# A change to a kernel

A Trainium2 kernel in Tile. Each change is traced through the code before it is run; then its result is given, and at the end why.

## The inputs

From the reference program:

~~~python
D_MODEL = 1024
BATCH = 1
SEQ = 256
DEPTH = 2
CTX_LEN = 256
GRID_W = 64
ATTN_HEADS = 8
ATTN_KV_HEADS = 2
HEAD_DIM = 64
WINDOW = 128
WBLOCK = 128
ROPE_THETA = 10000.0
HG_HEADS = 4
HG_DK = 128
HG_DV = 128
HG_CHUNK = 64
N_EXPERTS = 16
EXPERT_FF = 1024
CAPACITY_FACTOR = 2
N_MOD = 6
LN_EPS = 1e-6
DEEPNORM_ALPHA = (2 * DEPTH) ** 0.25
DEEPNORM_BETA = (8 * DEPTH) ** -0.25
ATTN_Q_DIM = ATTN_HEADS * HEAD_DIM
ATTN_KV_DIM = ATTN_KV_HEADS * HEAD_DIM
HG_K_DIM = HG_HEADS * HG_DK
HG_V_DIM = HG_HEADS * HG_DV
IN_SIZES = (ATTN_Q_DIM, ATTN_KV_DIM, ATTN_KV_DIM, HG_K_DIM, HG_K_DIM, HG_K_DIM, HG_V_DIM, HG_V_DIM, D_MODEL, D_MODEL)
IN_DIM = sum(IN_SIZES)
kernel_name = 'hybrid_swa_hgrn2_ecmoe_diffusion_block'
_drawn_inputs = setup_inputs
def setup_inputs(seed: int = 0) -> dict:
    key = jax.random.key(seed)
    ks = jax.random.split(key, 24)
    f32 = jnp.float32
    def nrm(k, shape, scale):
        return jax.random.normal(k, shape, f32) * scale
    D = D_MODEL
    return {
        'x': nrm(ks[0], (BATCH, SEQ, D), 1.0),
        'c': nrm(ks[1], (BATCH, D), 1.0),
        'ctx': nrm(ks[2], (BATCH, CTX_LEN, D), 1.0),
        'c_ctx': nrm(ks[3], (D,), 1.0),
        'w_mod': nrm(ks[4], (DEPTH, D, N_MOD * D), D ** -0.5),
        'b_mod': nrm(ks[5], (DEPTH, N_MOD * D), 0.02),
        'w_in': nrm(ks[6], (DEPTH, D, IN_DIM), D ** -0.5),
        'attn_sink': nrm(ks[7], (DEPTH, ATTN_HEADS), 1.0),
        'hgrn_lb_fw': nrm(ks[8], (DEPTH, HG_K_DIM), 0.5),
        'hgrn_lb_bw': nrm(ks[9], (DEPTH, HG_K_DIM), 0.5),
        'hgrn_norm_g': 1.0 + nrm(ks[10], (DEPTH, HG_V_DIM), 0.02),
        'w_branch_attn': nrm(ks[11], (DEPTH, ATTN_Q_DIM, D), DEEPNORM_BETA * ATTN_Q_DIM ** -0.5),
        'w_branch_hgrn': nrm(ks[12], (DEPTH, HG_V_DIM, D), DEEPNORM_BETA * HG_V_DIM ** -0.5),
        'w_out': nrm(ks[13], (DEPTH, D, D), DEEPNORM_BETA * D ** -0.5),
        'w_router': nrm(ks[14], (DEPTH, D, N_EXPERTS), D ** -0.5),
        'w_gate': nrm(ks[15], (DEPTH, N_EXPERTS, D, EXPERT_FF), D ** -0.5),
        'w_up': nrm(ks[16], (DEPTH, N_EXPERTS, D, EXPERT_FF), D ** -0.5),
        'w_down': nrm(ks[17], (DEPTH, N_EXPERTS, EXPERT_FF, D), DEEPNORM_BETA * EXPERT_FF ** -0.5),
        'ln_g': 1.0 + nrm(ks[18], (DEPTH, 2, D), 0.02),
        'ln_b': nrm(ks[19], (DEPTH, 2, D), 0.02),
    }
def setup_inputs(seed=0):
    import zlib
    import numpy as np
    out = dict(_drawn_inputs(seed))
    spreads = {}
    factors = {'ctx': 10.899,
     'b_mod': 4.84,
     'attn_sink': 48.417,
     'hgrn_lb_fw': 22.03,
     'hgrn_lb_bw': 8.0,
     'hgrn_norm_g': 34.956}
    for name, (base, spread) in spreads.items():
        noise = np.random.default_rng([zlib.crc32(name.encode()), seed]).standard_normal(out[name].shape)
        drawn = base * np.exp(spread * noise) if base else spread * noise
        out[name] = jnp.asarray(drawn.astype(out[name].dtype))
    for name, factor in factors.items():
        out[name] = (out[name] * factor).astype(out[name].dtype)
    return out
~~~

## The kernel

This version passes the check below. Parts that the changes do not touch are left out, as marked.

~~~python
import itertools
import math
from contextlib import ExitStack
import numpy as np
import concourse.bass as bass
import concourse.tile as tile
from concourse import mybir
from concourse._compat import with_exitstack
F32 = mybir.dt.float32
F32R = mybir.dt.float32r
I32 = mybir.dt.int32
AF = mybir.ActivationFunctionType
ALU = mybir.AluOpType
AX = mybir.AxisListType
PSUM = bass.MemoryType.PSUM
D = 1024
KT = D // 128
DEPTH = 2
HEADS = 8
DH = 64
NE = 16
CAP = 32
FF = 1024
HH = 4
IN_DIM = 5376
EPS = 1e-6
ALPHA = (2 * DEPTH) ** 0.25
O_QA, O_KA, O_VA, O_QH, O_ZF, O_ZB, O_IH, O_GH, O_GA, O_GB = (
    0, 512, 640, 768, 1280, 1792, 2304, 2816, 3328, 4352)
C_ID, C_ROT, C_COS, C_SIN, C_WM, C_TRI, C_ONE, C_IOTA, C_SEL, C_SUM, C_END = (
    0, 128, 256, 512, 768, 1024, 1152, 1280, 1312, 1408, 1424)
NEG = -1.0e30
PRI = 100
CH = 150
SPOTS = 24
LATE = (8, 4)
BURST = (1, 5)
WMP = 12
AHEAD = (2, 7)
EARLY = ((7,),(7,))
def _shape_tables():
    cst = np.zeros((128, C_END), np.float32)
    cst[:, C_ID:C_ID + 128] = np.eye(128)
    rot = np.zeros((128, 128), np.float32)
    for m in range(128):
        if m % 32 < 16:
            rot[m + 16, m] = -1.0
        else:
            rot[m - 16, m] = 1.0
    cst[:, C_ROT:C_ROT + 128] = rot
    t = np.arange(256)
    inv = (np.float32(10000.0) ** (-np.arange(16, dtype=np.float32) / np.float32(16))).astype(np.float32)
    for p in range(128):
        d = p % 64
        pos = (t // 64 if d < 32 else t % 64).astype(np.float32)
        ang = (pos * inv[d % 16]).astype(np.float32)
        cst[p, C_COS:C_COS + 256] = np.cos(ang)
        cst[p, C_SIN:C_SIN + 256] = np.sin(ang)
    p, j = np.arange(128)[:, None], np.arange(128)[None, :]
    cst[:, C_WM:C_WM + 128] = np.where(j <= p, 0.0, NEG)
    cst[:, C_WM + 128:C_WM + 256] = np.where(j >= p, 0.0, NEG)
    cst[:, C_TRI:C_TRI + 128] = (p < j)
    cst[:, C_ONE:C_ONE + 128] = 1.0
    cst[:, C_IOTA:C_IOTA + 32] = np.arange(1, 33)[None, :]
    msk = np.zeros((128, 6, 32), np.int32)
    s, u = (np.arange(128) % 32)[:, None], np.arange(32)[None, :]
    for i, m in enumerate((0, 1, 2, 4, 8, 16)):
        if m == 0:
            msk[:, i] = (s == u)
        else:
            msk[:, i] = ((s // (2 * m)) == (u // (2 * m))) & ((s // m) % 2 != (u // m) % 2)
    for j in range(3):
        cst[:, C_SEL + 32 * j:C_SEL + 32 * j + 32] = (np.arange(32) % 2 == j - 1) if j else 1.0
    for e in range(NE):
        cst[np.arange(128) % 32 == e, C_SUM + e] = 1.0
    return cst, msk.reshape(128, 6 * 32)
def _dram(t, offset, pattern):
    return bass.AP(tensor=t.tensor, offset=t.offset + offset, ap=pattern)
def _view(t, offset, pattern):
    return bass.AP(tensor=t.tensor, offset=t.offset + offset, ap=[list(t.ap[0])] + pattern)
def pairs(v, k):
    return v[:, 256 * (k // 2) + k % 2:256 * (k // 2) + 256:2]
class HL:
    def __init__(self, hi, lo):
        self.hi, self.lo = hi, lo
    def __getitem__(self, k):
        return HL(self.hi[k], self.lo[k])
@with_exitstack
def tile_kernel(ctx, tc, x, c, ctx_in, c_ctx, w_mod, b_mod, w_in, attn_sink, lb_fw, lb_bw, norm_g,
# ... lines 90 to 92 left out
    def pool(stack, name, bufs=1, **kw):
        return stack.enter_context(tc.tile_pool(name=name, bufs=bufs, reuse_waits="tile", **kw))
    P = pool(ctx, "P")
    T = pool(ctx, "T")
    PS = ctx.enter_context(tc.tile_pool(name="PS", bufs=1, space=PSUM))
    def ps(tag, bufs):
        return PS.tile([128, 512], F32, name=tag, tag=tag, bufs=bufs)
    def acc():
        return ps("acc", 2)
    def tr():
        return ps("tr", 1)
    def hsb():
        return ps("hs", 1)
    def ob():
        return ps("o", 1)
    def mdb():
        return ps("md", 1)
    turn = [0]
    def tr3():
        turn[0] += 1
        return (tr, hsb, mdb)[turn[0] % 3]()
    def scb():
        return ps("sc", 2)
    def t2(name, tag="t2", bufs=2):
        return T.tile([128, 512], F32, name=name, tag=tag, bufs=bufs)
    def te(name):
        return t2(name, "te", 2)
    def tp(name):
        return t2(name, "tp", 1)
    def in_order(chain, ins):
        if chain:
            tc.add_manual_dep(ins.ins, chain[0].ins.name,
                              mybir.DependencyInfo(mybir.DependencyClass.NoSync, mybir.DependencyReason.DATA),
                              reason="order")
        chain[:] = [ins]
    def mm3(p, a, b, start, stop, **kw):
        mm(p, a.hi, b.hi, start=start, stop=False, **kw)
        mm(p, a.hi, b.lo, start=False, stop=False, **kw)
        mm(p, a.lo, b.hi, start=False, stop=stop, **kw)
    first = []
# ... lines 133 to 135 left out
    cst = P.tile([128, C_END], F32, name="cst")
    in_order(first, nc.sync.dma_start(cst[:, :128], cst_d[:, :128]))
    ident = cst[:, C_ID:C_ID + 128]
    nhalf = P.tile([128, 8], F32, name="nhalf")
    nc.gpsimd.memset(nhalf, -0.5)
    neg = P.tile([128, 1], F32, name="neg")
# ... lines 142 to 144 left out
    ccol = P.tile([128, 16], F32, name="ccol")
    nc.vector.tensor_copy(ccol, pt[:, :16])
    scol = P.tile([128, KT, 32], F32, name="scol")
    nc.gpsimd.memset(scol, 0.0)
    sg = P.tile([128, 16], F32, name="sg")
# ... lines 150 to 152 left out
    msk = P.tile([128, 6, 32], I32, name="msk")
    nc.gpsimd.dma_start(msk.rearrange("p b c -> p (b c)"), msk_d)
    sink = P.tile([128, DEPTH, HEADS], F32, name="sink")
# ... lines 156 to 161 left out
    cols = P.tile([128, 24], F32, name="cols")
    nc.vector.tensor_copy(cols, pt[:, :24])
    ng = cols[:, 16:24]
    lbc = P.tile([128, 2, HH], F32, name="lbc")
    olb = P.tile([128, 2, HH], F32, name="olb")
    lt = P.tile([128, 4, 2, HH], F32, name="lt")
# ... lines 168 to 179 left out
    MT = {l: P.tile([128, 12, 4, 2], F32, name=f"modT{l}") for l in range(DEPTH)}
    BM = P.tile([128, DEPTH, 12, 4], F32, name="bmod")
# ... lines 182 to 194 left out
    def mod_cols(l, pm, a, q0, dq, ns):
        nc.vector.tensor_copy(a, pm[:, 0:256])
        pt = mdb()
        for m in range(2):
            nc.tensor.transpose(pt[:, 128 * m:128 * m + 128], pairs(a, m) if q0 in (6, 8) else a[:, 128 * m:128 * m + 128], ident)
        pv = pt[:, 0:256].rearrange("p (m q j r) -> p q j m r", m=2, q=2, j=2)
        for s in range(ns):
            for q in range(2):
                nc.vector.tensor_tensor(MT[l][:, q0 + dq * q, :, s].rearrange("p (j m) -> p j m", j=2), pv[:, q, :, :, s],
                                        BM[:, l, q0 + dq * q].rearrange("p (j m) -> p j m", j=2), op=ALU.add)
    def mod_first(M0, g):
        pm = mdb()
        for k in range(0, KT, 2):
            w = M0.tile([128, 2, 2, 256], F32, name="wmod", bufs=8)
            for a in range(2):
                in_order(first, nc.sync.dma_start(w[:, :, a], _dram(w_mod, k * 128 * 6 * D + a * D + 256 * g,
                                                                    [[6 * D, 128], [128 * 6 * D, 2], [1, 256]])))
            for kk in range(2):
                for j in range(4):
                    mm(pm[32 * j:32 * j + 32, 0:128], scol[:, k + kk, :], w[:, kk, j // 2, 128 * (j % 2):128 * (j % 2) + 128],
                       start=(k + kk == 0), stop=(k + kk == KT - 1))
        a = t2("row")[:, 0:128]
        nc.vector.tensor_copy(a, pm[:, 0:128])
        pt = mdb()
        nc.tensor.transpose(pt[:, 0:128], a, ident)
        pv = pt[:, 0:128].rearrange("p (q b r) -> p q b r", q=2, b=2)
        m = 2 * (g % 2)
        for s in range(2):
            nc.vector.tensor_tensor(MT[0][:, g // 2:4:2, m:m + 2, s], pv[:, :, :, s], BM[:, 0, g // 2:4:2, m:m + 2], op=ALU.add)
    def mod_steps(l, q0, ns):
        state = {}
        def load(k, md):
            w = md.tile([128, 1024], F32, name="wmod", tag="wmod", bufs=2)
            ins = nc.sync.dma_start(w, _dram(w_mod, l * D * 6 * D + k * 128 * 6 * D + 512 * q0, [[6 * D, 128], [1, 1024]]))
            if first:
                in_order(first[:], ins)
            state[k] = w
        def work(k, md):
            if k == 0:
                state["p"] = mdb()
            pm, w = state["p"], state.pop(k)
            for j in range(4):
                mm(pm[32 * j:32 * j + 32, 0:256], scol[:, k, :], w[:, 256 * j:256 * j + 256],
                   start=(k == 0), stop=(k == KT - 1))
            if k < KT - 1:
                return
            mod_cols(l, pm, md.tile([128, 256], F32, name="mrow", tag="mrow", bufs=1), q0, 1, ns)
        return [(lambda md, k=k: load(k, md), lambda md, k=k: work(k, md)) for k in range(KT)]
    def mcol(l, sec, k, s):
        return MT[l][:, 2 * sec + k // 4, k % 4, s:s + 1]
    def bcast_rows(l, sec, dst, S, after=()):
        for s in range(S):
            for h in range(2):
                p = tr3()
                for m in range(4):
                    ins = nc.tensor.transpose(p[:, 128 * m:128 * m + 128],
                                              MT[l][:, 2 * sec + h, m, s:s + 1].to_broadcast([128, 128]), ident)
                    if after:
                        in_order(list(after), ins)
                nc.scalar.copy(dst[:, s, 512 * h:512 * h + 512], p)
    pows = []
    def ln_stats(src, n, seq=None):
        st = T.tile([128, 2, 6], F32, name="st", tag="st" + n, bufs=2)
        mv = T.tile([128, 3], F32, name="mv", tag="mv" + n, bufs=3)
        for h in range(2):
            ins = nc.vector.bn_stats(st[:, h], src[:, 512 * h:512 * h + 512])
            if seq is not None:
                in_order(seq, ins)
        return ln_scale(st, mv, seq)
    def ln_scale(st, mv, seq=None):
        ins = nc.vector.bn_aggr(mv[:, 0:2], st)
        if seq is not None:
            in_order(seq, ins)
        ins = nc.vector.tensor_scalar(mv[:, 2:3], mv[:, 1:2], EPS, None, op0=ALU.add)
        if seq is not None:
            in_order(seq, ins)
        pows.append(nc.gpsimd.tensor_tensor(mv[:, 2:3], mv[:, 2:3], nhalf[:, 0:1], op=ALU.pow))
        return mv[:, 0:1], mv[:, 2:3]
    def ln_plain(dst, src, act=False, both=False, seq=None):
        mu, r = ln_stats(src, "p", seq)
        if both:
            nc.vector.tensor_scalar(dst[:, 0:512], src[:, 0:512], mu, r, op0=ALU.subtract, op1=ALU.mult)
            dst, src = dst[:, 512:], src[:, 512:]
        if act:
            m = T.tile([128, 1], F32, name="mr", tag="mr", bufs=2)
            nc.gpsimd.tensor_tensor(m, mu, r, op=ALU.mult)
            pows.append(nc.gpsimd.tensor_tensor(m, m, neg, op=ALU.mult))
            nc.scalar.activation(dst, src, AF.Identity, bias=m, scale=r)
        else:
            nc.vector.tensor_scalar(dst, src, mu, r, op0=ALU.subtract, op1=ALU.mult)
    def ln_params(l, i, dst, after=None):
        for d, src in zip(dst, (ln_g, ln_b)):
            if after:
                in_order(after, nc.sync.dma_start(d, _dram(src, (2 * l + i) * D, [[0, 128], [1, D]])))
            else:
                nc.gpsimd.dma_start(d, _dram(src, (2 * l + i) * D, [[0, 128], [1, D]]))
    def ln_affine(dst, src, lnp, share=False):
        mu, r = ln_stats(src, "a")
        nc.vector.scalar_tensor_tensor(dst, src, mu, lnp[0], op0=ALU.subtract, op1=ALU.mult)
        if share:
            nc.scalar.mul(dst, dst, r)
            nc.gpsimd.tensor_add(dst, dst, lnp[1])
        else:
            nc.vector.scalar_tensor_tensor(dst, dst, r, lnp[1], op0=ALU.mult, op1=ALU.add)
    def transposed(xh, s, k, sink_fn, p):
        for j in range(2):
            for i in range(2):
                nc.tensor.transpose(p[:, 256 * j + 128 * i:256 * j + 128 * i + 128],
                                    xh(2 * s + i)[:, 128 * (k + j):128 * (k + j) + 128], ident)
        for j in range(2):
            sink_fn(k + j, p[:, 256 * j:256 * j + 256], j)
    def modulate(eng, o, i, l, sec_sh, sec_sc, k, s):
        if eng:
            nc.vector.tensor_scalar(o, i, mcol(l, sec_sc, k, s), mcol(l, sec_sh, k, s), op0=ALU.mult, op1=ALU.add)
        else:
            nc.scalar.activation(o, i, AF.Identity, bias=mcol(l, sec_sh, k, s), scale=mcol(l, sec_sc, k, s))
    def to_uT(l, uT, xh, streams, banks=None, ks=range(0, KT, 2)):
        for k in ks:
            for s in streams:
                u = te("u")
                def sink_fn(kk, p, j):
                    modulate(j, u[:, 256 * j:256 * j + 256], p, l, 0, 1, kk, s)
                transposed(xh, s, k, sink_fn, banks[(k // 2 + 2 * s) % 4]() if banks else (tr, hsb, scb, scb, ob, acc)[(k + s) % 6]())
                d = uT[:, k:k + 2, 256 * s:256 * s + 256]
                uv = u.rearrange("p (a b) -> p a b", a=2)
                cast[:] = [nc.scalar.copy(d.hi, uv)]
                sub = nc.vector.tensor_sub(d.lo, uv, d.hi)
        return sub
    XX = []
    ready = []
    cast = []
    sX, sZ = ExitStack(), ExitStack()
    def new_X():
        for i, v in enumerate((x, ctx_in)):
            XP = pool(sX if i else ctx, f"X{i}", side="right")
            xt = XP.tile([128, 2, D], F32, name=f"X{i}")
            nc.gpsimd.dma_start(xt, _dram(v, 0, [[D, 128], [128 * D, 2], [1, D]]))
            XX.extend(xt[:, j, :] for j in range(2))
        return XX
    def xh_first(s0):
        L = pool(s0, "L0")
        xh0 = L.tile([128, 4, D], F32, name="xh0")
        for t in range(4):
            xi = L.tile([128, D], F32, name="xi", bufs=4)
            nc.scalar.dma_start(xi, (x if t < 2 else ctx_in)[0, 128 * (t % 2):128 * (t % 2) + 128, :])
            ln_plain(xh0[:, t, :], xi)
        return lambda t: xh0[:, t, :]
    def front(l, fillers, X=None, finish=None):
        last = l == DEPTH - 1
        S = 1 if last else 2
        NT = 2 * S
        TQ = 128 * NT
        wbase = l * D * IN_DIM
        st = ExitStack()
        HLp = pool(st, f"HL{l}")
        RW = pool(st, f"RW{l}")
        WM = pool(st, f"WM{l}")
        sU, sC = ExitStack(), ExitStack()
        def raw(name):
            return RW.tile([128, 2048], F32, name=name, tag="raw", bufs=3 if last else 2)
# ... lines 355 to 360 left out
        def filler(f):
            if f:
                f[0](WM)
                behind.append(f[1])
            if len(behind) > 0 or not f and behind:
                behind.pop(0)(WM)
        def fill():
            todo[0] += 1
            for _ in range(BURST[1] if last and todo[0] == BURST[0] else 0):
                filler(fillers.pop(0))
                todo[1] += 1
            while fillers and todo[1] * SPOTS < (todo[0] - 2) * nfill:
                filler(fillers.pop(0))
                todo[1] += 1
        H = pool(st, f"H{l}")
        U = pool(sU, f"U{l}")
        attnT = H.tile([128, 4, TQ], F32, name="attnT", tag="attnT")
        hgT = H.tile([128, 4, TQ], F32, name="hgT")
        qT = H.tile([128, 4, TQ], F32, name="qT", tag="qT")
        uT = HL(*(U.tile([128, KT, 512], F32R, name="uT" + n) for n in "hl"))
        def split(w, k, Z=None, busy=None, held=None):
            n = w.shape[1]
            hi = (Z or HLp).tile([128, 2048], F32R, name="wh", tag="wh", bufs=2)[:, :n]
            lo = (Z or HLp).tile([128, 2048], F32R, name="wl", tag="wl", bufs=2)[:, :n]
            for i in range(2):
                r = slice(n // 2 * i, n // 2 * i + n // 2)
                ins = nc.scalar.copy(hi[:, r], w[:, r])
                if held:
                    in_order([held], ins)
            busy = busy or ((nc.vector, None), (nc.gpsimd, None))
            n //= len(busy)
            for i, (eng, after) in enumerate(busy):
                r = slice(n * i, n * i + n)
                ins = eng.tensor_sub(lo[:, r], w[:, r], hi[:, r])
                if after:
                    in_order([after], ins)
            return HL(*(v.rearrange("p (k n) -> p k n", k=k) for v in (hi, lo)))
        def cols_tile(*segs, busy=None, held=None):
            fill()
            w = raw("win")
            wv = w.rearrange("p (k n) -> p k n", k=KT)
            o = 0
            for off, n in segs:
                ins = nc.sync.dma_start(wv[:, :, o:o + n], _dram(w_in, wbase + off, [[IN_DIM, 128], [128 * IN_DIM, KT], [1, n]]))
                in_order(first if l == 0 and not chained else first[:], ins)
                o += n
            return split(w, KT, None, busy, held)
        def fm(w, j, n, p=None, ks=range(KT)):
            p = acc() if p is None else p
            for k in ks:
                mm3(p[:, :n], w[:, k, 128 * j:128 * j + 128], uT[:, k, 0:n], k == 0, k == KT - 1)
            return p
        def hg_q(h, w, j, p=None):
            p = p or fm(w, j, TQ)
            q = C.tile([128, TQ], F32, name="qraw", bufs=2)
            sgt = t2("sgt")
            nc.scalar.activation(sgt[:, :TQ], p[:, :TQ], AF.Sigmoid)
            nc.vector.tensor_mul(q, p[:, :TQ], sgt[:, :TQ])
            return q
        def hg_z(h, d, w, j, K, F, p=None):
            p = p or fm(w, j, 512)
            nc.scalar.activation(F[:, d], p, AF.Sigmoid)
            nc.scalar.activation(K[:, d], p, AF.Sigmoid, scale=-1.0)
            if l > 0:
                dd = 1 - d
                nc.vector.tensor_scalar(F[:, d], F[:, d], olb[:, dd, h:h + 1], lbc[:, dd, h:h + 1],
                                        op0=ALU.mult, op1=ALU.add)
                nc.vector.tensor_scalar(K[:, d], K[:, d], olb[:, dd, h:h + 1], None, op0=ALU.mult)
        def hg_chain(h, q, K, F):
            Q = C.tile([128, 2, TQ], F32, name="Q")
            Dg = C.tile([128, NT, 32], F32, name="Dg")
            AT = C.tile([128, NT, 128], F32, name="AT", bufs=2)
            A1 = C.tile([128, S, 2, 128], F32, name="A1")
            A2 = C.tile([128, 2, 256], F32, name="A2")
            def mask(i):
                return msk[:, i, None, :].to_broadcast([128, NT, 32])
            def sums(Pr, sel, p, start, stop):
                pr = Pr.rearrange("p (t b u) -> p b t u", b=4, u=32)
                for b in range(4):
                    mm(p[32 * b:32 * b + 32, 0:32 * NT].rearrange("p (t u) -> p t u", u=32),
                       cst[:, C_SEL + 32 * sel:C_SEL + 32 * sel + 32], pr[:, b], start=start, stop=stop)
            def take(i, p):
                pv = p[:, :32 * NT].rearrange("p (t u) -> p t u", u=32)
                if i == 0:
                    nc.vector.tensor_tensor(Dg, pv, mask(0), op=ALU.mult)
                else:
                    nc.vector.copy_predicated(Dg, mask(i), pv)
# ... lines 448 to 455 left out
            def update(m):
                f, nf = Fm[0], 512 // m
                if m < 128:
# ... lines 459 to 463 left out
                    fn = C.tile([128, 2, nf // 2], F32, name=f"F{2 * m}")
# ... lines 465 to 485 left out
            for i, m in ((3, 4), (4, 8), (5, 16)):
                KM = tp("KM")[:, :TQ]
# ... lines 488 to 540 left out
        def hg_out(h, A, ihv):
# ... lines 542 to 552 left out
            hg = C.tile([128, TQ], F32, name="hg")
            nc.scalar.activation(hg, p[:, :TQ], AF.Square)
            r = T.tile([128, 4], F32, name="hr", tag="hr", bufs=2)[:, :NT]
# ... lines 556 to 564 left out
        def rope(dst, praw):
            qr = t2("qr")
            nc.scalar.copy(qr[:, 0:256], praw)
            p = tr()
            mm(p[:, :256], cst[:, C_ROT:C_ROT + 128], qr[:, 0:256], start=True, stop=True)
            nc.vector.tensor_tensor(qr[:, 256:512], p[:, :256], cst[:, C_SIN:C_SIN + 256], op=ALU.mult)
            nc.gpsimd.tensor_mul(qr[:, 0:256], qr[:, 0:256], cst[:, C_COS:C_COS + 256])
            nc.vector.tensor_add(dst, qr[:, 0:256], qr[:, 256:512])
        def attention(s, i2, qT, kT, va):
# ... lines 574 to 578 left out
            for g in range(2):
                eT = C.tile([128, 4, 4, 128], F32, name="eT")
                for i in range(4):
# ... lines 582 to 589 left out
                    v4 = T.tile([128, 6], F32, name="v4", tag="v4", bufs=4)
# ... lines 591 to 612 left out
        def chains():
            nonlocal C, kT, va, ihv
            C = pool(sC, f"C{l}")
            kT = C.tile([128, 4, 512], F32, name="kT")
            va = C.tile([128, 4, 128], F32, name="va")
            ihv = C.tile([128, 4, 512], F32, name="ihv")
        def blk_gate(h, w, j, p=None):
            p = p or fm(w, j, TQ)
            nc.scalar.activation(hgT[:, h, :], p[:, :TQ], AF.Sigmoid)
            nc.vector.tensor_mul(hgT[:, h, :], hgT[:, h, :], p[:, :TQ])
        def blk_ka(w, j):
            p = fm(w, j, 512)
            kr = t2("kr")
            rope(kr[:, 0:256], p[:, 0:256])
            nc.scalar.copy(kr[:, 256:512], p[:, 256:512])
            for g in range(2):
                for h in range(2):
                    (nc.scalar.copy if h else nc.vector.tensor_copy)(kT[64 * h:64 * h + 64, 2 * g + h, :],
                                                                     kr[64 * g:64 * g + 64, :])
        def blk_va(w, j):
            p = fm(w, j, 512)
            vr = t2("vr")
            nc.scalar.copy(vr, p)
            pt = tr()
            for t in range(4):
                nc.tensor.transpose(pt[:, 128 * t:128 * t + 128], vr[:, 128 * t:128 * t + 128], ident)
            nc.vector.tensor_copy(va.rearrange("p a b -> p (a b)"), pt)
        def blk_qa(i, w, j):
            p = fm(w, j, TQ)
            rope(qT[:, i, 0:256], p[:, 0:256])
            if S == 2:
                nc.scalar.copy(qT[:, i, 256:512], p[:, 256:512])
        def blk_ih(j, w):
            for t in range(4):
                p = acc()
                for k in range(KT):
                    mm3(p[:, :256], uT[:, k, 128 * t:128 * t + 128], w[:, k, :], k == 0, k == KT - 1)
                nc.scalar.copy(ihv[:, t, 256 * j:256 * j + 256], p[:, :256])
        def head_w(h, i=None):
            if i is None:
                return [head_w(h, i) for i in range(2)]
            if i:
                return cols_tile((O_ZB + 128 * h, 128), (O_GH + 128 * h, 128))
            return cols_tile((O_QH + 128 * h, 128), (O_ZF + 128 * h, 128))
        def head_in(h, ps=None):
            K = C.tile([128, 2, 512], F32, name="K", bufs=2)
            F = C.tile([128, 2, 512], F32, name="F", bufs=2)
            w = None if ps else head_w(h, 0)
            q = hg_q(h, w, 0, ps and ps[0])
            hg_z(h, 1, w, 1, K, F, ps and ps[1])
            w = None if ps else head_w(h, 1)
            hg_z(h, 0, w, 0, K, F, ps and ps[2])
            with tc.high_priority(offset=CH):
                A = hg_chain(h, q, K, F)
            blk_gate(h, w, 1, ps and ps[3])
            return A
        def kv_in():
            nc.gpsimd.memset(kT[64:128, 0:4:2, :], 0.0)
            nc.gpsimd.memset(kT[0:64, 1:4:2, :], 0.0)
            w = cols_tile((O_KA, 256))
            blk_ka(w, 0)
            blk_va(w, 1)
        def q_in(i):
            w = cols_tile((O_QA + 256 * i, 256), busy=marks[i] if marks else None, held=held[i] if held else None)
            for j in range(2):
                blk_qa(2 * i + j, w, j)
        def ih_in(i):
            blk_ih(i, cols_tile((O_IH + 256 * i, 256)))
        marks, held = [], []
        def second(s):
            if s:
                t = X[2:4]
                for i in range(2):
                    finish(s, i)
                    ln_plain(t[i], X[2 * s + i], True, i == 1)
                to_uT(l, uT, lambda i: t[i - 2 * s], (s,))
                ready[:] = []
                sZ.close()
                sX.close()
                chains()
                return
            t = [v.rearrange("p a b -> p (a b)") for v in (attnT, hgT)]
            seq, p, m = [], [], T.tile([128, 2], F32, name="mr2", tag="mr2")
            def shift(i, mu, r):
                in_order(seq, nc.vector.scalar_tensor_tensor(m[:, i:i + 1], mu, -1.0, r, op0=ALU.mult, op1=ALU.mult))
            finish(0, 0, None, seq)
            for part in range(3):
                finish(0, 0, part, seq)
            mu, r = ln_stats(X[0], "p", seq)
            p.append(pows[-1])
            finish(0, 1, 0, seq)
            shift(0, mu, r)
            a = nc.scalar.activation(t[0], X[0], AF.Identity, bias=m[:, 0:1], scale=r)
            finish(0, 1, 1, seq)
            finish(0, 1, 2, seq)
            mu, r = ln_stats(X[1], "p", seq)
            p.append(pows[-1])
            shift(1, mu, r)
            nc.scalar.activation(t[1][:, 512:], X[1][:, 512:], AF.Identity, bias=m[:, 1:2], scale=r)
            in_order(seq, nc.vector.tensor_scalar(t[1][:, :512], X[1][:, :512], mu, r, op0=ALU.subtract, op1=ALU.mult))
            chain = to_uT(l, uT, lambda i: t[i], (0,), (scb, ob, scb, acc))
            ready[:] = [chain]
            marks.extend(([(nc.gpsimd, p[0])] * 3 + [(nc.gpsimd, p[1])], [(nc.vector, chain)] * 2))
            held.extend((None, a))
        sgs = {}
        def gate(b, n2):
            w = cols_tile(((O_GA, O_GB)[b] + 128 * n2, 256))
            for j in range(2):
                p = fm(w, j, TQ)
                v = H.tile([128, TQ], F32, name="sgs", tag="sgs", bufs=2 * ahead)
                nc.scalar.activation(v, p[:, :TQ], AF.Sigmoid)
                sgs[b, n2 + j] = v
        order = [(b, n2) for n2 in range(0, KT, 2) for b in range(2)]
        pending = list(order)
        def next_gate():
            gate(*pending.pop(0))
        att = lambda s, i: attention(s, i, qT, kT, va) if s < S else None
        A = {}
        if last:
            second(0)
            q_in(0)
            q_in(1)
# ... lines 735 to 751 left out
        else:
            with ExitStack() as s0:
                xh0 = xh_first(s0)
                M0 = pool(s0, "M0")
                segs = ((O_QH, O_ZF), (O_ZB, O_GH))
                ws0, rw0 = [], []
                for i in range(2):
                    fill()
                    rw0.append(raw("win").rearrange("p (k n) -> p k n", k=KT))
                    ws0.append(HL(*(HLp.tile([128, 2048], F32R, name="w" + n, tag="w" + n, bufs=2).rearrange(
                        "p (k n) -> p k n", k=KT) for n in "hl")))
                def first_w(g):
                    ks = slice(2 * g, 2 * g + 2)
                    for i in range(2):
                        for j in range(2):
                            in_order(first, nc.sync.dma_start(rw0[i][:, ks, 128 * j:128 * j + 128], _dram(
                                w_in, wbase + 256 * g * IN_DIM + segs[i][j], [[IN_DIM, 128], [128 * IN_DIM, 2], [1, 128]])))
                    for i in range(2):
                        in_order(cast, nc.scalar.copy(ws0[i].hi[:, ks], rw0[i][:, ks]))
                        (nc.gpsimd if i else nc.vector).tensor_sub(ws0[i].lo[:, ks], rw0[i][:, ks], ws0[i].hi[:, ks])
                for g in range(5):
                    if g < 4:
                        mod_first(M0, g)
                        to_uT(l, uT, xh0, range(2), (scb, ob, scb, scb), (2 * g,))
                        first_w(g)
                    if g == 0:
                        ps0 = [acc(), acc(), hsb(), tr()]
                    if g == 3:
                        chained.append(1)
                    for i in range(4 if g else 0):
                        fm(ws0[i // 2], i % 2, TQ, ps0[i], range(2 * g - 2, 2 * g))
                in_order(first, nc.sync.dma_start(cst[:, 128:], cst_d[:, 128:]))
            chains()
            A[0] = head_in(0, ps0)
# ... lines 786 to 805 left out
        X = X or new_X()
        TG = TQ // 2
        yin = {}
        for g in (1, 0):
            Y = pool(sR, f"Y{g}{l}", side="right")
            yin[g] = HL(*(Y.tile([128, KT, TG], F32R, name="yin" + n) for n in "hl"))
        sG = ExitStack()
        G = pool(sG, f"G{l}", side="right")
        ah = []
        for b, src in enumerate((attnT, hgT)):
            v = HL(G.tile([128, 4, TQ], F32R, name=f"ah{b}h"),
                   H.tile([128, 4, TQ], F32R, name=f"ah{b}l", tag=("qT", "attnT")[b]))
# ... lines 818 to 843 left out
        def out_w(h, kh):
            w = raw("wo")
            nc.sync.dma_start(w.rearrange("p (k n) -> p k n", k=4),
                              _dram(w_out, l * D * D + 512 * kh * D + 512 * h, [[D, 128], [128 * D, 4], [1, 512]]))
            wo[h, kh] = split(w, 4, None if h else WO)
        for i, bn in enumerate(order):
            if 0 < i <= len(order) - ahead:
                next_gate()
                if i == len(order) - ahead:
                    sU.close()
                    WO = pool(st, f"WO{l}")
# ... lines 855 to 882 left out
    def moe(l, X, M, slots):
        last = l == DEPTH - 1
        S = 1 if last else 2
        NT = 2 * S
        loads = []
        def eload(src, e):
            ts = []
            for h in range(4):
                w = next(slots)()
                w = w.rearrange("p (k n) -> p k n", k=2)
                in_order(loads, nc.sync.dma_start(w, _dram(src, (l * NE + e) * D * FF + 256 * h * FF, [[2 * FF, 128], [FF, 2], [1, FF]])))
                ts.append(w)
            return ts
        def eload_cols(src, e):
            ts = []
            for h in range(4):
                w = next(slots)().rearrange("p (k n) -> p k n", k=KT)
                for i in range(2):
                    in_order(loads, nc.sync.dma_start(w[:, i::2], _dram(src, (l * NE + e) * D * FF + i * FF + 256 * h,
                                                                        [[2 * FF, 128], [256 * FF, KT // 2], [1, 256]])))
                ts.append(w)
            return ts
        def wrow(ts, k):
            return ts[k // 2][:, k % 2]
# ... lines 907 to 913 left out
        bcol = T.tile([128, 2], F32, name="bcol", tag="bcol")
# ... lines 915 to 923 left out
        def route(s):
            pb = hsb if s else tr
            pl = pb()
            aff = T.tile([128, 2, NE], F32, name="aff", tag="aff", bufs=2)
            wk = t2("wk")[:NE, :]
            afT, wk = wk[:, 0:256], wk[:, 256:512]
            for i in range(2):
# ... lines 931 to 945 left out
                r4 = T.tile([128, 4], F32, name="r4", tag="r4", bufs=2)
# ... lines 947 to 953 left out
            mx = T.tile([NE, 8], F32, name="mx", tag="mx", bufs=2)
# ... lines 955 to 965 left out
            mk = T.tile([128, 2, NE], F32, name="mk", tag="mk", bufs=2)
            return aff, mk, pt[:, :2 * NE].rearrange("p (i e) -> p i e", i=2)
        OHs = {}
        def onehot(gi, s):
            if s == 0:
                OHs[gi % 2] = (M.get("OH") or late["OH"]) if gi % 2 else OH
            mk = rt[s][1 if gi else 2]
            nc.vector.tensor_tensor(OHs[gi % 2][:, 2 * s:2 * s + 2], iota,
                                    mk[:, :, 4 * gi:4 * gi + 4, None].to_broadcast([128, 2, 4, CAP]), op=ALU.is_equal)
            if gi == 0:
                nc.vector.tensor_copy(*rt[s][1:])
        def weights(gi, s):
            OW = t2("OW")[:, :256].rearrange("p (i e c) -> p i e c", i=2, c=CAP)
# ... lines 979 to 984 left out
            if gi == 3 and s == 0:
# ... lines 986 to 994 left out
                o4s.append(o4)
        def gather(gi, s, after=()):
            for k4 in range(0, KT, 4):
                p = tr3() if gi else (ob, acc)[k4 // 4]()
# ... lines 999 to 1009 left out
        for s in range(S):
            with tc.high_priority(offset=PRI):
                rt.append(route(s))
        OH = tp("OH")[:, :256 * S].rearrange("p (t e c) -> p t e c", e=4, c=CAP)
        for s in range(S):
# ... lines 1015 to 1017 left out
        def combine(gi, s):
            for t in range(2 * s, 2 * s + 2):
                for hh in range(2):
                    hs = slice(512 * hh, 512 * hh + 512)
                    p = tr3() if gi < 3 else (scb, hsb)[hh]()
                    mm(p, M["oT"][:, s, 128 * (t % 2):128 * (t % 2) + 128], Y[:, s, hs], start=True, stop=True)
                    if gi == 0:
                        ins = nc.vector.scalar_tensor_tensor(X[t][:, hs], X[t][:, hs], ALPHA, p, op0=ALU.mult, op1=ALU.add)
                    else:
                        ins = nc.vector.tensor_add(X[t][:, hs], X[t][:, hs], p)
                    if ready:
                        in_order(list(ready), ins)
        end, stats = [], []
        def end_begin():
            for t in range(2):
                for hh in range(2):
                    hs = slice(512 * hh, 512 * hh + 512)
                    p = (tr, hsb, mdb, scb)[2 * t + hh]()
                    mm(p, ident, X[t][:, hs], start=True, stop=False, skip_group_check=True)
                    mm(p, M["oT"][:96, 0, 128 * t:128 * t + 128], Y[:96, 0, hs], start=False, stop=False, skip_group_check=True)
                    end.append(p)
                stats.append((T.tile([128, 4, 6], F32, name="st", tag="st4", bufs=2), T.tile([128, 3], F32, name="mv", tag="mva", bufs=3)))
        def end_products(c, py, hT, w, Yc):
            cs = slice(256 * (c % 2), 256 * (c % 2) + 256)
            for kt in range(KT):
                j, m = kt // NB, kt % NB
                r = MW * (kt % G)
                mm(py[r:r + MW, cs], hT[:, 128 * m + MW * j:128 * m + MW * j + MW], w[:, kt], start=(kt < G), stop=(kt >= KT - G))
            nc.vector.tensor_tensor(Yc, py[:, cs], g2[:, 256 * c:256 * c + 256], op=ALU.mult)
        def end_first(c, Yc):
            cs = slice(256 * (c % 2), 256 * (c % 2) + 256)
            for t in range(2):
                p = end[2 * t + c // 2]
                mm(p[:, cs], o4s[0][:, 128 * t:128 * t + 128], Yc, start=False, stop=True, skip_group_check=True)
            for t in range(2):
                nc.vector.bn_stats(stats[t][0][:, c], end[2 * t + c // 2][:, cs])
        def end_second(c, Yc):
            v = Y[96:128, 1, 256 * c:256 * c + 256]
            nc.gpsimd.tensor_copy(v, Yc[32:64])
            nc.gpsimd.tensor_add(v, v, Yc[96:128])
        G = 2 if S == 2 else 4
        MW = 128 // G
        NW = FF // G
        NB = NW // 128
        for gi in range(4):
# ... lines 1063 to 1131 left out
        ln_params(l, 1, lnp, loads)
        def finish(s, i, part=None, seq=None):
            t = 2 * s + i
            if s:
                if i == 0:
                    combine(3, s)
                ln_affine(X[t], X[t], lnp)
            elif part is None:
                stats[:] = [ln_scale(*v, seq) for v in stats]
            elif part < 2:
                hs = slice(512 * part, 512 * part + 512)
                in_order(seq, nc.vector.scalar_tensor_tensor(X[t][:, hs], end[2 * t + part], stats[t][0], lnp[0][:, hs],
                                                             op0=ALU.subtract, op1=ALU.mult))
            else:
                in_order(seq, nc.vector.scalar_tensor_tensor(X[t], X[t], stats[t][1], lnp[1], op0=ALU.mult, op1=ALU.add))
        def finish_out():
            sc = [ln_scale(*v) for v in stats]
            m = T.tile([128, 1], F32, name="mr", tag="mr", bufs=2)
# ... lines 1150 to 1170 left out
    X, sR, st = front(0, fillers)
    sR.close()
    st.close()
    def moe_pools(l, st, S, zones, right=()):
        M, slots, once = {}, [], []
# ... lines 1176 to 1178 left out
        for z, names in enumerate((right,) + zones if right else zones):
            Z = pool(sZ, f"ZR{l}", side="right") if names is right else pool(st, f"Z{l}{z}")
            for n in names:
                if isinstance(n, int):
                    for i in range(n):
                        w = 2304 if z == 2 + (right != ()) else 2048
                        slots.append(lambda Z=Z, i=i, w=w: Z.tile([128, w], F32, name=f"w{i}", tag=f"w{i}")[:, :2048])
                elif n not in shapes:
                    once.append(lambda Z=Z, n=n: Z.tile([128, 2048], F32, name="w" + n, tag=n))
                    parts.append((n, lambda Z=Z, n=n: Z.tile([128, 2048], F32, name=n, tag=n)))
                else:
                    M[n] = Z.tile([128] + shapes[n], F32, name=n, tag=n)
                    if n == ("xh" if l else "xs"):
                        M["lnp"] = lambda Z=Z, n=n: (lambda v: (v[:, 0], v[:, 1]))(Z.tile([128, 2, D], F32, name="lnp", tag=n))
# ... lines 1193 to 1213 left out
    X, sR, st = front(1, sum((mod_steps(1, q0, 1) for q0 in (4, 6, 8, 10)), []), XX, finish)
# ... lines 1215 to 1220 left out
_INS = ['x', 'c', 'ctx', 'c_ctx', 'w_mod', 'b_mod', 'w_in', 'attn_sink', 'hgrn_lb_fw', 'hgrn_lb_bw',
        'hgrn_norm_g', 'w_branch_attn', 'w_branch_hgrn', 'w_out', 'w_router', 'w_gate', 'w_up', 'w_down',
        'ln_g', 'ln_b']
_OUTS = [((1, 256, 1024), 'float32')]
def kernel(**inputs):
# ... lines 1226 to 1233 left out
    cst, msk = _shape_tables()
    named += [("cst", cst), ("msk", msk)]
    for name, a in named:
        arrays[f"in_{name}_dram"] = a
        args.append(nc.dram_tensor(f"in_{name}_dram", a.shape, _mybir.dt.from_np(a.dtype), kind="ExternalInput").ap())
    for i, (shape, dtype) in enumerate(_OUTS):
        dt = _mybir.dt.from_np(_np.dtype(dtype))
        args.append(nc.dram_tensor(f"out_{i}_dram", shape, dt, kind="ExternalOutput").ap())
# ... lines 1242 to 1247 left out
~~~

## The check

Each version is built for the chip and then run in the instruction-level simulator with its race detector on. The run must end, and the outputs must be finite and agree with the reference within bounds. A version can fail by a data race, a semaphore race, a deadlock, NaN or inf, wrong values, a read of memory that it has not written, or a refusal by the build. The simulator fills memory that was never written with NaN and refuses most reads of bytes that still belong to an earlier tile. Tile gives a tile its slot at its first write; tiles of one tag take their slots in the order in which the code first writes them, while other ready work may be reordered; a deadlock over slots is found when the kernel is built. The race detector takes semaphore waits and drains, with what follows from them, as order. Queue order serves between TensorE's matmuls and transposes, except in the row-tile case below; on another engine it does not order a compute instruction's write after an earlier compute instruction's read, whatever the distance. It also counts as data races, when nothing orders them, two engines on one PSUM bank and 32-partition quadrant, reads included; two matmuls from different row tiles of one tiling mode into one bank and quadrant; and two Pool instructions in which different Q7 cores both read or both write the same 16 partitions, the cores being counted from each operand's start partition. A wait on an engine's compute instruction covers its earlier compute instructions. Most reads of SBUF or PSUM bytes last written under another tensor's name are refused, padding included.

## Change 1, to the kernel above

~~~diff
--- before.py
+++ after.py
@@ -205,7 +205,7 @@
     def mod_first(M0, g):
         pm = mdb()
         for k in range(0, KT, 2):
-            w = M0.tile([128, 2, 2, 256], F32, name="wmod", bufs=8)
+            w = M0.tile([128, 2, 2, 256], F32, name="wmod", bufs=6)
             for a in range(2):
                 in_order(first, nc.sync.dma_start(w[:, :, a], _dram(w_mod, k * 128 * 6 * D + a * D + 256 * g,
                                                                     [[6 * D, 128], [128 * 6 * D, 2], [1, 256]])))
@@ -378,24 +378,16 @@
         hgT = H.tile([128, 4, TQ], F32, name="hgT")
         qT = H.tile([128, 4, TQ], F32, name="qT", tag="qT")
         uT = HL(*(U.tile([128, KT, 512], F32R, name="uT" + n) for n in "hl"))
-        def split(w, k, Z=None, busy=None, held=None):
+        def split(w, k, Z=None):
             n = w.shape[1]
             hi = (Z or HLp).tile([128, 2048], F32R, name="wh", tag="wh", bufs=2)[:, :n]
             lo = (Z or HLp).tile([128, 2048], F32R, name="wl", tag="wl", bufs=2)[:, :n]
-            for i in range(2):
+            for i, eng in enumerate((nc.vector, nc.gpsimd)):
                 r = slice(n // 2 * i, n // 2 * i + n // 2)
-                ins = nc.scalar.copy(hi[:, r], w[:, r])
-                if held:
-                    in_order([held], ins)
-            busy = busy or ((nc.vector, None), (nc.gpsimd, None))
-            n //= len(busy)
-            for i, (eng, after) in enumerate(busy):
-                r = slice(n * i, n * i + n)
-                ins = eng.tensor_sub(lo[:, r], w[:, r], hi[:, r])
-                if after:
-                    in_order([after], ins)
+                nc.scalar.copy(hi[:, r], w[:, r])
+                eng.tensor_sub(lo[:, r], w[:, r], hi[:, r])
             return HL(*(v.rearrange("p (k n) -> p k n", k=k) for v in (hi, lo)))
-        def cols_tile(*segs, busy=None, held=None):
+        def cols_tile(*segs):
             fill()
             w = raw("win")
             wv = w.rearrange("p (k n) -> p k n", k=KT)
@@ -404,7 +396,7 @@
                 ins = nc.sync.dma_start(wv[:, :, o:o + n], _dram(w_in, wbase + off, [[IN_DIM, 128], [128 * IN_DIM, KT], [1, n]]))
                 in_order(first if l == 0 and not chained else first[:], ins)
                 o += n
-            return split(w, KT, None, busy, held)
+            return split(w, KT)
         def fm(w, j, n, p=None, ks=range(KT)):
             p = acc() if p is None else p
             for k in ks:
@@ -637,8 +629,8 @@
             for t in range(4):
                 nc.tensor.transpose(pt[:, 128 * t:128 * t + 128], vr[:, 128 * t:128 * t + 128], ident)
             nc.vector.tensor_copy(va.rearrange("p a b -> p (a b)"), pt)
-        def blk_qa(i, w, j):
-            p = fm(w, j, TQ)
+        def blk_qa(i, w, j, p=None):
+            p = p or fm(w, j, TQ)
             rope(qT[:, i, 0:256], p[:, 0:256])
             if S == 2:
                 nc.scalar.copy(qT[:, i, 256:512], p[:, 256:512])
@@ -673,12 +665,11 @@
             blk_ka(w, 0)
             blk_va(w, 1)
         def q_in(i):
-            w = cols_tile((O_QA + 256 * i, 256), busy=marks[i] if marks else None, held=held[i] if held else None)
+            w = cols_tile((O_QA + 256 * i, 256))
             for j in range(2):
                 blk_qa(2 * i + j, w, j)
         def ih_in(i):
             blk_ih(i, cols_tile((O_IH + 256 * i, 256)))
-        marks, held = [], []
         def second(s):
             if s:
                 t = X[2:4]
@@ -692,28 +683,63 @@
                 chains()
                 return
             t = [v.rearrange("p a b -> p (a b)") for v in (attnT, hgT)]
-            seq, p, m = [], [], T.tile([128, 2], F32, name="mr2", tag="mr2")
+            m = T.tile([128, 2], F32, name="mr2", tag="mr2", bufs=1)
+            raws, ws = [], []
+            for i in range(2):
+                w = raw("win").rearrange("p (k n) -> p k n", k=KT)
+                in_order(first[:], nc.sync.dma_start(w, _dram(w_in, wbase + O_QA + 256 * i, [[IN_DIM, 128], [128 * IN_DIM, KT], [1, 256]])))
+                raws.append(w)
+                ws.append(HL(*(HLp.tile([128, 2048], F32R, name="w" + n, tag="w" + n, bufs=2).rearrange(
+                    "p (k n) -> p k n", k=KT) for n in "hl")))
+            seq, pool_seq, act_seq = [], [], []
+            def high(i, h):
+                ks = slice(4 * h, 4 * h + 4)
+                in_order(act_seq, nc.scalar.copy(ws[i].hi[:, ks], raws[i][:, ks]))
+            def low(i, c, eng, chain):
+                ks = slice(2 * c, 2 * c + 2)
+                in_order(chain, eng.tensor_sub(ws[i].lo[:, ks], raws[i][:, ks], ws[i].hi[:, ks]))
             def shift(i, mu, r):
-                in_order(seq, nc.vector.scalar_tensor_tensor(m[:, i:i + 1], mu, -1.0, r, op0=ALU.mult, op1=ALU.mult))
+                in_order(seq, nc.vector.tensor_scalar(m[:, i:i + 1], mu, -1.0, r, op0=ALU.mult, op1=ALU.mult))
             finish(0, 0, None, seq)
+            for ins in pows[-2:]:
+                in_order(pool_seq, ins)
+            high(0, 0)
+            low(0, 0, nc.gpsimd, pool_seq)
             for part in range(3):
                 finish(0, 0, part, seq)
             mu, r = ln_stats(X[0], "p", seq)
-            p.append(pows[-1])
+            in_order(pool_seq, pows[-1])
+            low(0, 1, nc.gpsimd, pool_seq)
             finish(0, 1, 0, seq)
             shift(0, mu, r)
-            a = nc.scalar.activation(t[0], X[0], AF.Identity, bias=m[:, 0:1], scale=r)
+            in_order(act_seq, nc.scalar.activation(t[0], X[0], AF.Identity, bias=m[:, 0:1], scale=r))
+            high(1, 0)
+            low(1, 0, nc.gpsimd, pool_seq)
             finish(0, 1, 1, seq)
+            fill()
+            fill()
             finish(0, 1, 2, seq)
             mu, r = ln_stats(X[1], "p", seq)
-            p.append(pows[-1])
+            in_order(pool_seq, pows[-1])
+            high(0, 1)
+            high(1, 1)
             shift(1, mu, r)
-            nc.scalar.activation(t[1][:, 512:], X[1][:, 512:], AF.Identity, bias=m[:, 1:2], scale=r)
+            in_order(act_seq, nc.scalar.activation(t[1][:, 512:], X[1][:, 512:], AF.Identity, bias=m[:, 1:2], scale=r))
             in_order(seq, nc.vector.tensor_scalar(t[1][:, :512], X[1][:, :512], mu, r, op0=ALU.subtract, op1=ALU.mult))
-            chain = to_uT(l, uT, lambda i: t[i], (0,), (scb, ob, scb, acc))
+            low(1, 1, nc.gpsimd, pool_seq)
+            low(0, 2, nc.gpsimd, pool_seq)
+            low(1, 2, nc.gpsimd, pool_seq)
+            chain = to_uT(l, uT, lambda i: t[i], (0,), (scb, ob, scb, ob))
             ready[:] = [chain]
-            marks.extend(([(nc.gpsimd, p[0])] * 3 + [(nc.gpsimd, p[1])], [(nc.vector, chain)] * 2))
-            held.extend((None, a))
+            seq = [chain]
+            low(0, 3, nc.vector, seq)
+            low(1, 3, nc.vector, seq)
+            ps = [acc(), acc(), hsb(), tr()]
+            for k in range(0, KT, 2):
+                for j in range(4):
+                    fm(ws[j // 2], j % 2, TQ, ps[j], (k, k + 1))
+            for j in range(4):
+                blk_qa(j, None, 0, ps[j])
         sgs = {}
         def gate(b, n2):
             w = cols_tile(((O_GA, O_GB)[b] + 128 * n2, 256))
@@ -730,8 +756,6 @@
         A = {}
         if last:
             second(0)
-            q_in(0)
-            q_in(1)
             next_gate()
             next_gate()
             second(1)
@@ -754,21 +778,22 @@
                 xh0 = xh_first(s0)
                 M0 = pool(s0, "M0")
                 segs = ((O_QH, O_ZF), (O_ZB, O_GH))
-                ws0, rw0 = [], []
+                ws0 = []
                 for i in range(2):
                     fill()
-                    rw0.append(raw("win").rearrange("p (k n) -> p k n", k=KT))
                     ws0.append(HL(*(HLp.tile([128, 2048], F32R, name="w" + n, tag="w" + n, bufs=2).rearrange(
                         "p (k n) -> p k n", k=KT) for n in "hl")))
                 def first_w(g):
-                    ks = slice(2 * g, 2 * g + 2)
+                    ks, rw = slice(2 * g, 2 * g + 2), []
                     for i in range(2):
+                        w = M0.tile([128, 2, 256], F32, name="wfirst", bufs=4)
                         for j in range(2):
-                            in_order(first, nc.sync.dma_start(rw0[i][:, ks, 128 * j:128 * j + 128], _dram(
+                            in_order(first, nc.sync.dma_start(w[:, :, 128 * j:128 * j + 128], _dram(
                                 w_in, wbase + 256 * g * IN_DIM + segs[i][j], [[IN_DIM, 128], [128 * IN_DIM, 2], [1, 128]])))
-                    for i in range(2):
-                        in_order(cast, nc.scalar.copy(ws0[i].hi[:, ks], rw0[i][:, ks]))
-                        (nc.gpsimd if i else nc.vector).tensor_sub(ws0[i].lo[:, ks], rw0[i][:, ks], ws0[i].hi[:, ks])
+                        rw.append(w)
+                    for i, w in enumerate(rw):
+                        in_order(cast, nc.scalar.copy(ws0[i].hi[:, ks], w))
+                        (nc.gpsimd if i else nc.vector).tensor_sub(ws0[i].lo[:, ks], w, ws0[i].hi[:, ks])
                 for g in range(5):
                     if g < 4:
                         mod_first(M0, g)
@@ -1019,7 +1044,7 @@
             for t in range(2 * s, 2 * s + 2):
                 for hh in range(2):
                     hs = slice(512 * hh, 512 * hh + 512)
-                    p = tr3() if gi < 3 else (scb, hsb)[hh]()
+                    p = tr3() if gi < 3 else scb()
                     mm(p, M["oT"][:, s, 128 * (t % 2):128 * (t % 2) + 128], Y[:, s, hs], start=True, stop=True)
                     if gi == 0:
                         ins = nc.vector.scalar_tensor_tensor(X[t][:, hs], X[t][:, hs], ALPHA, p, op0=ALU.mult, op1=ALU.add)
~~~

### Trace

1. Hunks in order.
- `wmod` in `M0`: bufs 8 to 6, 4 KiB per slot.
- `split` and `cols_tile` lose `busy` and `held`. The two halves become copy plus `tensor_sub`, on Vector and then Pool.
- `blk_qa` gains `p`. `q_in` loses its marks.
- `second(0)`: both query weights are loaded early into `raw` (tag `raw`, 3 slots) and split in pieces into `wh`/`wl` (2 slots each). There are three order chains, two `fill()` calls, and banks `(scb, ob, scb, ob)` for `to_uT`. Then come four open PSUM tiles `[acc(), acc(), hsb(), tr()]`, a projection loop and four `blk_qa` calls. `shift` becomes a `tensor_scalar`.
- The calls `q_in(0)` and `q_in(1)` leave the `last` branch.
- Layer 0: the raw first weights move to `wfirst` tiles in `M0`, 4 slots of 2 KiB.
- `combine`: for gi 3, `scb()` alone.

2. Space in `M0`. `wmod` goes from 8 × 4096 = 32768 bytes to 6 × 4096 = 24576. `wfirst` adds 4 × 2 × 256 × 4 = 8192. The sum is 32768, as before. In `mod_first` one g writes four `wmod` tiles (k = 0, 2, 4, 6), and each is read only by the matmuls of its own k. With six slots, g=1's third tile takes the slot of g=0's first, whose readers are written earlier. That closes.

3. `first_w(g)`. At g=0 two `wfirst` tiles are filled at columns 0:128 and 128:256 of both k rows, then read whole by `scalar.copy(ws0[i].hi[:, 0:2], w)` and the `tensor_sub`. Shapes are [128,2,256] on both sides. At g=2 the slots of g=0 come back, and their readers precede. At g=3 `ks` is 6:8. All bytes have a writer.

4. Split coverage in `second(0)`. `high(i, h)` covers k 4h to 4h+3 for (0,0), (1,0), (0,1), (1,1). `low` covers (0,0), (0,1), (1,0), (1,1), (0,2), (1,2), (0,3), (1,3). Is any `low` written before its `high`? `low(0,1)` reads k 2:4 from `high(0,0)`. `low(1,0)` follows `high(1,0)`. `low(0,2)` and `low(1,2)` follow `high(0,1)` and `high(1,1)`. None is early, and all eight k rows of both weights are written.

5. Order chains. `stats[:] = [ln_scale(*v, seq) for v in stats]` appends two entries to `pows`, so `pows[-2:]` is exactly those. `pool_seq` holds only Pool instructions, `act_seq` only Scalar ones, and `seq` only Vector ones. Each edge points to an instruction written earlier, so the edges alone form no cycle.

6. `shift`: `tensor_scalar(m, mu, -1.0, r, mult, mult)` gives -mu·r. Both AP operands are [128,1] fp32 in SBUF, start at partition 0, and the other scalar is an immediate. The value equals that of the old form.

7. Banks left by `end_begin`: `end[0]` tr, `end[1]` hs, `end[2]` md, `end[3]` sc. `finish(0,0,0)` and `finish(0,0,1)` read tr and hs. `finish(0,1,0)` reads md, and `finish(0,1,1)` reads sc. The first `fill()` stands after these. With `BURST = (1, 5)` it takes five fillers, and k=0 calls `mdb()`, whose earlier tile is already read in code order. The second fill tests `5 * 24 < 0` and takes none (on the assumption that `todo` starts at zero, since its line is left out). No circular wait here.

8. `to_uT` with banks (scb, ob, scb, ob): k = 0, 2, 4, 6 index 0, 1, 2, 3. Each tile is consumed by its own `modulate` calls before the next tile of that tag is needed. `te` has 2 slots and frees after the `tensor_sub`. Closed.

9. The projection. `ps` is local to `second`. `acc` and the others resolve `ps` in `tile_kernel`, so the helper is not shadowed. The loop for k = 0, 2, 4, 6 and j = 0..3 calls `fm(ws[j // 2], j % 2, 256, ps[j], (k, k + 1))`. Start falls at k=0 and stop at k=7, one bank per group. The four banks are acc, acc, hs, tr. The single slot of tag `tr` (`return ps("tr", 1)`) now belongs to `ps[3]` from its first matmul.

10. When can `ps[3]` be released? Its last reader is in `blk_qa(3, None, 0, ps[3])`, namely `nc.scalar.copy(qr[:, 0:256], praw)` inside `rope`. S is 1, so nothing else reads it. But what does `blk_qa(0, ...)` need first? `rope` runs `qr = t2("qr")`, the copy from `ps[0]`, then `p = tr()` and `mm(p[:, :256], ...)`. That `tr` tile is written after `ps[3]` in code, so it needs `ps[3]`'s slot and waits for its release.

11. Could the copy of `blk_qa(3)` run ahead of that matmul and free the bank? It writes a fourth `qr`. `def t2(name, tag="t2", bufs=2)` gives all four one tag with two slots, first written in code order.
- qr0 takes slot A, and its copy from `ps[0]` runs.
- qr1 takes slot B, and its copy from `ps[1]` runs.
- qr2 needs qr0 released. qr0's accessors include the rotation matmul, the `tensor_tensor` from `p` into `qr[:, 256:512]`, and the `tensor_add`. All of them stand behind rope 0's `tr` tile.
- qr3 needs qr1 released, and qr1 is behind rope 1's `tr` tile, which comes after rope 0's.

So rope 0's matmul waits on `ps[3]`; `ps[3]` waits on the copy into qr3; qr3 waits on slots held by qr0 and qr1; and those wait on rope 0's matmul. The cycle closes in any reordering, because order within a tag is fixed.

12. Does layer 0's similar `ps0` list with `tr()` contradict this? There `ps[3]` goes to `blk_gate`, which writes `hgT` and multiplies in place, taking neither a `t2` slot nor a new bank. Its reader can run early, so that list has no such cycle. The old `q_in` held only `acc` tiles when `rope` asked for `tr`, and each call ended before the next needed a third `qr`.

13. Remaining: `combine(3, 1)` uses `scb()` four times over two slots. Each is read by the `tensor_add` that follows, so it closes. `blk_qa`'s `p or fm(...)` follows the form of `hg_q`.

14. Weighing. Layouts, coverage, space and chains hold on the printed lines. The one fault is the slot cycle among tag `tr` (one slot) and tag `t2` (two slots) in the four `blk_qa` calls. It holds on every schedule and would be met during scheduling at build, before any simulated value. The forecast is a deadlock.

Verdict before the run: it deadlocks (chance of passing: 3 in 100).

### Result

The version deadlocked.

~~~text
DeadlockException: Deadlock detected!
Tile tr_6882 (needed by I-6883, InstMatmult from kernel.py::561) is waiting for a slot of tag 'tr' (without tag= or offset=, a tile's tag is its name) of pool 'PS' (bufs=1); all of that tag's slots are held by tr_6783.
Tile qr_6894 (needed by I-6895, InstTensorCopy from kernel.py::559) is waiting for a slot of tag 't2' of pool 'T' (bufs=2); all of that tag's slots are held by qr_6880, qr_6887.
Tile hs_7086 (needed by I-7087, InstMatmult from kernel.py::302) is waiting for a slot of tag 'hs' (without tag= or offset=, a tile's tag is its name) of pool 'PS' (bufs=1); all of that tag's slots are held by hs_6782.
Tile wh_7486 (needed by I-7488, InstTensorCopy from kernel.py::387) is waiting for a slot of tag 'wh' (without tag= or offset=, a tile's tag is its name) of pool 'HL1' (bufs=2); all of that tag's slots are held by wh_7200, wh_7273.
Tile win_7809 (needed by I-7810, InstDMACopy from kernel.py::396) is waiting for a slot of tag 'raw' of pool 'RW1' (bufs=3); all of that tag's slots are held by win_7484, win_7616, win_7736.
Tile md_10087 (needed by I-10088, InstMatmult from kernel.py::199) is waiting for a slot of tag 'md' (without tag= or offset=, a tile's tag is its name) of pool 'PS' (bufs=1); all of that tag's slots are held by md_9926.
If the tiles on a line above must be live at the same time, raise bufs= for their tag or give some of them another tag.
  line 1267, in kernel: with _tile.TileContext(nc, schedule_with_timeline_sim=True) as tc:
~~~

## Trying a fix

Steps 10 and 11 found this fault: `tr_6882` is rope 0's tile, `tr_6783` is `ps[3]`, `qr_6894` is qr3, and `qr_6880` and `qr_6887` are qr0 and qr1. The repair must put `ps[3]` in a bank that `rope` never requests; tag `sc` is free after `to_uT`.

~~~diff
--- before.py
+++ after.py
@@ -735,5 +735,5 @@
             low(0, 3, nc.vector, seq)
             low(1, 3, nc.vector, seq)
-            ps = [acc(), acc(), hsb(), tr()]
+            ps = [acc(), acc(), hsb(), scb()]
             for k in range(0, KT, 2):
                 for j in range(4):
~~~

Rope 0 can take `tr` while `ps[3]` stays open, so qr0 and qr1 release and qr2 and qr3 follow. The new `sc` tile needs only a slot whose `modulate` readers come earlier; `combine(3, 1)` then waits for `blk_qa(3)`, which needs nothing from `combine`. Using `mdb()` instead would meet the fillers' open tile. The bank count is unchanged. A race or wrong value hidden by the failed build remains the main risk. Chance of passing: 88 in 100.

The patched version passed the check.

The run confirms that the cycle is gone; the patched version was not run on a chip. The patch cures the fault and keeps the change. It gives up one `sc` slot from the projection until the copy in `blk_qa(3)`. "`combine(3, 1)` then waits for `blk_qa(3)`" is too strong: `return ps("sc", 2)` leaves `combine` another slot. The remark on `mdb()` rests on left-out lines. `ob()` was another place for `ps[3]`, not tried. "The repair must put `ps[3]` in a bank that `rope` never requests" is too strict: calling `blk_qa(3)` before the other three would let its copy release `ps[3]` before any `rope` asks for `tr`. The tile `qr_6894` is qr2, not qr3: the names rise by seven from one `rope` call to the next, from `qr_6880` to `qr_6887` to `qr_6894`. The cycle is the same, because qr3 cannot be first written before qr2.

## Why change 1 failed

The deciding rule is stated with the check: tiles of one tag are first written in code order, so it is a deadlock when all slots of a tag are held and none can be released until a later tile of that tag has been written. The slot counts are in the helpers `tr` and `t2`. Before the change each `q_in` call projected into `acc` tiles only, so `rope` always found `tr` free to come round. With `ps[3]` in `sc`, that holds again.

On a chip. The build stops while the instructions are being ordered, so no program exists and nothing reaches a chip.

The trace in hindsight. The forecast of a deadlock was right, and steps 10 and 11 decided it: step 10 found that rope 0's `tr` tile "needs `ps[3]`'s slot", and step 11 carried this through the `qr` slots. Step 7 assumed the start value of `todo`, whose line is left out, and marked it so. The patched version keeps the `fill()` calls, the `to_uT` banks, the order chains and the `wfirst` tiles cleared in steps 2 to 9, and it passed with them together. No second fault showed.

To carry over. When a change opens several tiles at once and then drains them through a helper, check whether the helper takes a slot of a tag whose slots are all still held, and whether the reader that would free one is queued behind the helper's own limited slots.
